# A change to a kernel

A Trainium2 kernel in Tile for eight cores. Each change is traced through the code before it is run; then its result is given, and at the end why.

## The inputs

From the reference program:

~~~python
D_MODEL = 1024
BATCH = 1
SEQ = 512
DEPTH = 2
DA_HEADS = 4
DA_QK_DIM = 64
DA_V_DIM = 2 * DA_QK_DIM
DA_WIDTH = DA_HEADS * DA_V_DIM
Q_BLOCK = 128
HG_HEADS = 4
HG_K = 128
HG_V = 128
HG_KW = HG_HEADS * HG_K
HG_WIDTH = HG_HEADS * HG_V
HG_CHUNK = 64
SG_GROUPS = 8
SG_CHUNK = 128
SG_WIDTH = D_MODEL
SG_GROUP_DIM = SG_WIDTH // SG_GROUPS
REL_BUCKETS = 32
REL_MAX_DIST = 128
D_FF = -(-8 * D_MODEL // (3 * 256)) * 256
N_EVEN = (DEPTH + 1) // 2
N_ODD = DEPTH // 2
EVEN_SPLITS = (DA_WIDTH, DA_WIDTH, DA_WIDTH, HG_KW, HG_KW, HG_KW, HG_WIDTH, HG_WIDTH)
EVEN_IN = sum(EVEN_SPLITS)
ODD_IN = 2 * SG_WIDTH
EPS = 1e-6
kernel_name = 'hybrid_diffattn_hgrn2_sgu_encoder'
_drawn_inputs = setup_float32
def setup_float32(seed: int = 0) -> dict:
    key = jax.random.key(0)
    ks = jax.random.split(key, 22)
    def nrm(k, shape, scale):
        return jax.random.normal(k, shape, jnp.float32) * scale
    return {
        'x': nrm(ks[0], (BATCH, SEQ, D_MODEL), 1.0),
        'rel_bias': nrm(ks[1], (REL_BUCKETS, DA_HEADS), 0.5),
        'norm_mix': 1.0 + nrm(ks[2], (DEPTH, D_MODEL), 0.02),
        'norm_ffn': 1.0 + nrm(ks[3], (DEPTH, D_MODEL), 0.02),
        'norm_final': 1.0 + nrm(ks[4], (D_MODEL,), 0.02),
        'w_in_even': nrm(ks[5], (N_EVEN, D_MODEL, EVEN_IN), D_MODEL ** -0.5),
        'w_out_even': nrm(ks[6], (N_EVEN, DA_WIDTH + HG_WIDTH, D_MODEL), (DA_WIDTH + HG_WIDTH) ** -0.5),
        'lambda_q1': nrm(ks[7], (N_EVEN, DA_QK_DIM), 0.1),
        'lambda_k1': nrm(ks[8], (N_EVEN, DA_QK_DIM), 0.1),
        'lambda_q2': nrm(ks[9], (N_EVEN, DA_QK_DIM), 0.1),
        'lambda_k2': nrm(ks[10], (N_EVEN, DA_QK_DIM), 0.1),
        'da_subln': 1.0 + nrm(ks[11], (N_EVEN, DA_V_DIM), 0.02),
        'hg_lb_fwd': nrm(ks[12], (N_EVEN, HG_KW), 0.1),
        'hg_lb_bwd': nrm(ks[13], (N_EVEN, HG_KW), 0.1),
        'hg_norm': 1.0 + nrm(ks[14], (N_EVEN, HG_V), 0.02),
        'w_in_odd': nrm(ks[15], (N_ODD, D_MODEL, ODD_IN), D_MODEL ** -0.5),
        'sg_norm': 1.0 + nrm(ks[16], (N_ODD, SG_WIDTH), 0.02),
        'sg_w': nrm(ks[17], (N_ODD, SG_GROUPS, SG_CHUNK, SG_CHUNK), SG_CHUNK ** -0.5),
        'sg_b': 1.0 + nrm(ks[18], (N_ODD, SG_GROUPS, SG_CHUNK), 0.1),
        'w_out_odd': nrm(ks[19], (N_ODD, SG_WIDTH, D_MODEL), SG_WIDTH ** -0.5),
        'w_ffn_in': nrm(ks[20], (DEPTH, D_MODEL, 2 * D_FF), D_MODEL ** -0.5),
        'w_ffn_out': nrm(ks[21], (DEPTH, D_FF, D_MODEL), D_FF ** -0.5),
    }
def setup_float32(seed=0):
    import zlib
    import numpy as np
    out = dict(_drawn_inputs(seed))
    spreads = {}
    factors = {'norm_ffn': 3.325,
     'norm_final': 23.544,
     'lambda_q2': 6.661,
     'lambda_k2': 8.0,
     'da_subln': 4.415,
     'hg_norm': 6.483,
     'sg_norm': 106.75,
     'lambda_q1': 64.0,
     'lambda_k1': 64.0,
     'sg_b': 21.487}
    for name, (base, spread) in spreads.items():
        noise = np.random.default_rng([zlib.crc32(name.encode()), seed]).standard_normal(out[name].shape)
        drawn = base * np.exp(spread * noise) if base else spread * noise
        out[name] = __import__('jax').numpy.asarray(drawn.astype(out[name].dtype))
    for name, factor in factors.items():
        out[name] = (out[name] * factor).astype(out[name].dtype)
    return out
def setup_inputs():
    return {k: jnp.asarray(v).astype(jnp.bfloat16) for k, v in setup_float32(0).items()}
~~~

## The kernel

This version passes the check below. Parts that the changes do not touch are left out, as marked.

~~~python
import contextlib
import numpy as np
import ml_dtypes
import concourse.bass as bass
from concourse import mybir
ALL = ("core_a", "core_b", "hbm")
BF = mybir.dt.bfloat16
F32 = mybir.dt.float32
ACT = mybir.ActivationFunctionType
OP = mybir.AluOpType
AX = mybir.AxisListType
G = [list(range(8))]
# ... lines 13 to 22 left out
def _bucket(rel):
# ... lines 24 to 27 left out
    for i, t in enumerate((12, 16, 23, 32, 46, 64, 91)):
        if n < t:
            return base + 8 + i
    return base + 15
def _scan_matrices():
    M = np.zeros((128, NL), np.float32)
    for li, B in enumerate(LEVELS):
        for t in range(128):
            mid = (t // (2 * B)) * 2 * B + B
            if t >= mid:
                M[mid:t + 1, li * 128 + t] = 1
            else:
                M[t + 1:mid, li * 128 + t] = 1
    for t in range(128):
        M[:t + 1, 7 * 128 + t] = 1
        M[t + 1:, 8 * 128 + t] = 1
    return M
def _block_masks():
    m = np.zeros((128, 5, 32), np.float32)
    for li, B in enumerate((8, 4, 2, 1)):
        for j in range(128):
            for i in range(32):
                jj = j % 32
                if jj // (2 * B) == i // (2 * B) and (jj // B) % 2 == 0 and (i // B) % 2 == 1:
                    m[j, li, i] = 1
    for j in range(128):
# ... lines 54 to 59 stand in the diff
    Mr = M.copy()
    for b in range(9):
        Mr[:, b * 128:(b + 1) * 128] = M[::-1, b * 128:(b + 1) * 128][:, ::-1]
    K = _block_masks()
    Kr = K[::-1, :, ::-1]
    cb = np.zeros((8, 128, CW), np.float32)
    for c in range(8):
        cb[c, :, 0:NL] = M if c % 2 == 0 else Mr
        cb[c, :, NL:NL + 160] = (K if c % 2 == 0 else Kr).reshape(128, 160)
    cs = np.zeros((128, SW), np.float32)
    cs[:, 0:128] = np.eye(128)
    cs[:, 128:256] = np.eye(128)[::-1]
    for b in range(4):
        for p in range(16):
            cs[16 * b + p, 256 + 16 * (3 - b) + p] = 1
            cs[64 + 16 * b + p, 256 + 16 * (3 - b) + p] = 1
    cf = np.zeros((8, 128, 132), np.float32)
    for c in range(8):
        for i in range(128):
            cf[c, i, i % 64] = 1
        cf[c, :, 64:128] = cf[c, :, 0:64]
        cf[c, :, 128] = 1 - c % 2
# ... lines 82 to 92 left out
def kernel(tc, ins, outs):
    nc = tc.nc
    PE, DVE, AC, POOL, SP = nc.tensor, nc.vector, nc.scalar, nc.gpsimd, nc.sync
    out = outs[0][0]
    cb_d, cs_d, cf_d, oh_d = (nc.inline_tensor(a, name=n) for a, n in zip(_constants(), ("k_cb", "k_cs", "k_cf", "k_oh")))
    pid = SP.partition_id()
    par = pid % 2
    head = pid // 2
    x = ins["x"][0]
    with contextlib.ExitStack() as st:
        sb = st.enter_context(tc.sbuf_pool(name="sb", bufs=1))
# ... lines 104 to 112 left out
        tc.keep_in_program_order(AC.preload_act_table_set("natural_log_exp_and_others"))
        cs = sb.tile([128, SW], BF, name="cs")
        AC.dma_start(out=cs[:], in_=cs_d[:, :])
        nrow0 = sb.tile([8, 128], BF, name="nrow0")
        POOL.dma_start(out=nrow0[:], in_=ins["norm_mix"][0].rearrange("(k p) -> k p", p=128))
        nrow = sb.tile([35, 128], BF, name="nrow")
        POOL.dma_start(out=nrow[0:16, :], in_=ins["norm_mix"][:, :].rearrange("l (k p) -> (l k) p", p=128))
        oh = sb.tile([32, 1280], BF, name="oh")
        rb = sb.tile([32, 1], BF, name="rb")
        POOL.dma_start(out=rb[:], in_=ins["rel_bias"][:, :])
        POOL.dma_start(out=nrow[16:32, :], in_=ins["norm_ffn"][:, :].rearrange("l (k p) -> (l k) p", p=128))
        POOL.dma_start(out=nrow[32:33, :], in_=ins["hg_norm"][:, :])
        POOL.dma_start(out=nrow[33:34, :], in_=ins["da_subln"][:, :])
        POOL.dma_start(out=nrow[34:35, :], in_=ins["sg_norm"][:, :])
        lamt = sb.tile([128, 4, 64], BF, name="lamt")
        for i, n in enumerate(("lambda_q1", "lambda_k1", "lambda_q2", "lambda_k2")):
            POOL.dma_start(out=lamt[:, i, :], in_=ins[n][0].partition_broadcast(128))
        xt = []
        xr = x.rearrange("(b p) d -> b p d", p=128)
        for a in range(4):
            t = [par * 3, par + 1, 2 - par, 3 - par * 3][a]
            xa = bg.tile([128, 1024], BF, name=f"x{a}", tag="ev")
            SP.dma_start(out=xa[:], in_=xr[bass.ds(t, 1)].squeeze(0))
            xt.append(xa[:])
        W = ins["w_in_even"][0].rearrange("(k p) n -> p k n", p=128)
        win = sb.tile([128, 8, 896], BF, name="win", tag="win")
        wtok, wch = win[:, :, 0:384], win[:, :, 384:896]
        def load_w(dst, off):
            SP.dma_start(out=dst, in_=W[:, :, bass.ds(off, 128)])
        cb = sb.tile([128, CW], BF, name="cb")
        cf = sb.tile([128, 132], F32, name="cf")
        load_w(wtok[:, :, 0:128], 2048 + par * 512 + head * 128)
        load_w(wch[:, :, 0:128], 1536 + head * 128)
        SP.dma_start(out=cb[:], in_=cb_d[bass.ds(pid, 1)].squeeze(0))
        load_w(wtok[:, :, 128:256], 3072 + head * 128)
        SP.dma_start(out=oh[:], in_=oh_d[:, bass.ds(par * 1280, 1280)])
        SP.dma_start(out=cf[:], in_=cf_d[bass.ds(pid, 1)].squeeze(0))
        load_w(wch[:, :, 128:256], 512 + head * 128)
        load_w(wch[:, :, 256:384], 0 + head * 128)
# ... lines 152 to 177 stand in the diff
        P64, P64b = cs[0:64, 256:320], cs[64:128, 256:320]
        fold, foldp = cf[:, 0:64], cf[:, 0:128]
        m0, m1 = cf[:, 128:129], cf[:, 129:130]
        nlow = sb.tile([2, 1], F32, name="nlow")
        DVE.tensor_scalar(nlow[:], I[0:2, 1:2], -1.0, None, OP.mult)
        halves = sb.tile([128, 3, 3, 128], BF, name="halves")
        half_k, half_q = halves[:, 0], halves[:, 1]
        for l, B in enumerate((64, 32, 16)):
            for z in range(2):
                POOL.memset(halves[:, 2, l].rearrange("p (n z b) -> p n z b", z=2, b=B)[:, :, z], 1.0 - z)
        for i in range(2):
            POOL.tensor_scalar(halves[:, i], halves[:, 2], cf[:, 130 + i:131 + i], cf[:, 129 - i:130 - i], OP.mult, OP.add)
        onesf = sb.tile([64, 128], F32, name="onesf")
        POOL.memset(onesf[:], 1.0)
        nhalf = sb.tile([128, 64], F32, name="nhalf")
        DVE.memset(nhalf[:], -0.5)
        neg1 = sb.tile([128, 1], F32, name="neg1")
        DVE.memset(neg1[:], -1.0)
        ones128 = sb.tile([128, 128], BF, name="ones128")
        DVE.memset(ones128[:], 1.0)
        onesb = ones128[:, 0:1]
        one1 = sb.tile([1, 128], BF, name="one1")
        DVE.memset(one1[:], 1.0)
        def warm(n, r=1):
            w = bank("warm")
            rhs = ones128[:].unsqueeze(1).broadcast_to([128, r, 128])
            for i in range(n):
                tc.keep_in_program_order(PE.matmul(w[:, 0:128 * r].rearrange("p (r t) -> p r t", r=r), lhsT=ones128[:], rhs=rhs, start=True, stop=True))
        def rstd_of(ms, name, eps=True):
            w = ms.shape[-1]
            r = sb.tile([ms.shape[0], w], F32, name=name)
            if eps:
                POOL.tensor_scalar(r[:], ms, EPS, None, OP.add)
                ms = r[:]
            POOL.tensor_tensor(r[:], ms, nhalf[0:ms.shape[0], 0:w], OP.pow)
# ... lines 213 to 215 left out
        def rstd_act(ms, out_, tmp):
            AC.activation(tmp, ms, ACT.Ln, bias=epst[0:ms.shape[0]])
            AC.activation(out_, tmp, ACT.Exp, scale=-0.5)
        def sig(dst, src, n, name, tag=None):
            e = wk.tile([128, n], BF, name=name + "e", tag="sge")
            AC.activation(e[:], src, ACT.Exp, scale=-1.0)
# ... lines 222 to 224 left out
            AC.activation(dst, l[:], ACT.Exp, scale=-1.0)
# ... lines 226 to 228 left out
        PE.transpose(pt[:, 0:8], nrow0[:], I[0:8, 0:8])
# ... lines 230 to 232 left out
        for a in range(4):
# ... lines 234 to 243 left out
            for h in range(2):
                tp = bank("tp")
                for k in range(4):
                    PE.matmul(tp[:, k * 128:(k + 1) * 128], lhsT=xt[a][:, h * 512 + k * 128:h * 512 + (k + 1) * 128], rhs=dr[:], start=True, stop=True)
# ... lines 248 to 256 left out
        payA = sb.tile([128, 8, 4, 16], BF, name="payA")
        payB = sb.tile([128, 8, 4, 16], BF, name="payB")
        pz = bank("pz")
        for a in range(4):
            z = pz[:, a * 128:(a + 1) * 128]
            for k in range(8):
                PE.matmul(z, lhsT=hnT[:, k, a * 128:(a + 1) * 128], rhs=wtok[:, k, 0:128], start=k == 0, stop=k == 7)
        def chan(lo, n, name):
            p = bank(name)
            for k in range(8):
                PE.matmul(p[:, 0:n], lhsT=wch[:, k, lo:lo + 128], rhs=hnT[:, k, 0:n], start=k == 0, stop=k == 7)
            return p
        def tok(lo, tiles, name):
            p = bank(name)
            for a in range(tiles):
                for k in range(8):
                    PE.matmul(p[:, a * 128:(a + 1) * 128], lhsT=hnT[:, k, a * 128:(a + 1) * 128], rhs=wtok[:, k, lo:lo + 128], start=k == 0, stop=k == 7)
# ... lines 274 to 284 left out
        PE.transpose(pt[:, 0:35], nrow[:], I[0:35, 0:35])
        DVE.tensor_copy(gT[:], pt[:, 0:35])
        gmix1, gffn = gT[:, 8:16], [gT[:, 16:24], gT[:, 24:32]]
        hgc = gT[:, 32:33]
        subc = sb.tile([128, 1], F32, name="subc")
        DVE.tensor_scalar(subc[:], gT[:, 33:34], 0.8, None, OP.mult)
        bd = nc.dram_tensor("bd_scr", [1408], BF)
        brow = sb.tile([1, 1408], BF, name="brow", tag="wfo2")
        POOL.memset(brow[:, 1280:1408], 0.0)
        for lo, hi in ((0, 512), (512, 1024), (1024, 1280)):
            pb = bank("pb")
            PE.matmul(pb[0:1, 0:hi - lo], lhsT=rb[:], rhs=oh[:, lo:hi], start=True, stop=True)
            DVE.tensor_copy(brow[:, lo:hi], pb[0:1, 0:hi - lo])
        SP.dma_start(out=bd[:], in_=brow[0])
        hank = sb.tile([128, 5, 128], BF, name="hank")
        bap = bd[:]
        hank_src = bass.AP(bap.tensor, bap.offset, [[1, 128], [256, 5], [1, 128]])
        SP.dma_start(out=hank[:], in_=hank_src)
        xown = sb.tile([128, 512], BF, name="xown")
        xo = x.rearrange("(b r p) (h f) -> r h b p f", b=4, p=16, h=2)
        for h in range(2):
            SP.dma_start(out=xown[64 * h:64 * h + 64, :], in_=xo[bass.ds(pid, 1)].squeeze(0)[h])
# ... lines 307 to 316 stand in the diff
        dq = sb.tile([128, 256], BF, name="dq")
        E = sb.tile([128, 9, 4, 128], BF, name="E", tag="wfo1")
        def decays(c):
            for a in range(4):
                pd = bank2("pd")
                PE.matmul(pd[:, 0:384], lhsT=lT[:, a, :], rhs=MT[:, c * 384:(c + 1) * 384], start=True, stop=True)
                AC.activation(E[:, 3 * c:3 * c + 3, a, :], pd[:, 0:384].rearrange("p (l i) -> p l i", l=3), ACT.Exp, scale=-1.0)
        lz = wk.tile([128, 512], F32, name="lz", tag="sgl")
        AC.activation(lz[:], ez[:], ACT.Ln, bias=1.0)
        fz = wk.tile([128, 512], BF, name="fz", tag="sge")
        AC.activation(fz[:], lz[:], ACT.Exp, scale=-1.0)
        decays(0)
        DVE.tensor_tensor(kk[:].rearrange("p a i -> p (a i)"), ez[:], fz[:], OP.mult)
        kT = sb.tile([128, 512], BF, name="kT", tag="s2")
        tk = bank("tk", BF)
        for a in range(4):
            PE.transpose(tk[:, a * 128:(a + 1) * 128], kk[:, a, :], I)
        DVE.tensor_copy(kT[:], tk[:, 0:512])
        decays(1)
        sq = wk.tile([128, 512], BF, name="sq", tag="act")
        sig(sq[:], pq[:], 512, "sq")
        DVE.tensor_tensor(qT[:], sq[:], pq[:], OP.mult)
# ... lines 339 to 350 left out
        smaj = lambda ap: ap.rearrange("p (b R t) -> p b R t", b=2, R=8)
        km = sb.tile([128, 3, 512], BF, name="km")
        qm = sb.tile([128, 3, 512], BF, name="qm")
        for m_, t_, h_ in ((km, kT, half_k), (qm, qT, half_q)):
            for l in (2, 0, 1):
                (POOL if l == 2 else DVE).tensor_tensor(m_[:, l].rearrange("p (a i) -> p a i", a=4), r4(t_), h_[:, l, :].unsqueeze(1).broadcast_to([128, 4, 128]), OP.mult)
# ... lines 357 to 365 left out
        POOL.tensor_tensor(Kx[:, 7], Ef[:, 8], kT[:], OP.mult)
        DVE.tensor_tensor(Qx[:, 6], Ef[:, 6], qT[:], OP.mult)
        POOL.tensor_tensor(Qx[:, 7], Ef[:, 7], qT[:], OP.mult)
# ... lines 369 to 374 left out
        POOL.tensor_scalar(QX[:, 0, :], xq(7, 2), T32[:, 1:2], None, OP.mult)
        POOL.tensor_scalar(QX[:, 2, :], xq(7, 3), T32[:, 2:3], None, OP.mult)
        POOL.tensor_scalar(QX[:, 1, :], QX[:, 2, :], T32[:, 1:2], None, OP.mult)
        le = sb.tile([128, 2, 64], F32, name="le")
        POOL.tensor_tensor(le[:, 0], lamt[:, 0], lamt[:, 1], OP.mult)
        POOL.tensor_tensor(le[:, 1], lamt[:, 2], lamt[:, 3], OP.mult)
# ... lines 381 to 388 left out
        for qa in range(2):
            es, rs = [], []
            ess.append((es, rs))
# ... lines 392 to 394 left out
            for s in range(2):
                pss = bank("pss")
                P = slice(64 * s, 64 * s + 64)
                PE.matmul(pss[:], lhsT=dq[P, qa * 128:(qa + 1) * 128], rhs=dk[P, :], start=True, stop=False)
                PE.matmul(pss[:], lhsT=J, rhs=hank[:, 1 - qa:5 - qa, :], start=False, stop=True)
# ... lines 400 to 406 left out
                es.append(e)
                rs.append(r)
# ... lines 409 to 413 left out
            dgs.append(dg)
        pat = bank2("pat")
        for a in range(4):
            PE.matmul(pat[:, a * 128:(a + 1) * 128], lhsT=xk(0, a), rhs=xq(0, a), start=a == 0, stop=False, skip_group_check=True)
        for l, B in ((1, 64), (2, 32)):
            for a in range(4):
                for q in range(128 // B):
                    s2 = slice(B * q, B * q + B)
                    c2 = slice(a * 128 + B * q, a * 128 + B * q + B)
                    PE.matmul(pat[s2, c2], lhsT=Kx[:, l, c2], rhs=Qx[:, l, c2], start=False, stop=False, skip_group_check=True)
# ... lines 424 to 427 left out
        for l0, l1 in ((4, 5), (0, 4)):
# ... lines 429 to 431 left out
            for lv in range(l0, l1):
                for a in range(4):
                    for q in range(4):
                        s1 = slice(a * 128 + 32 * q, a * 128 + 32 * q + 32)
                        s2 = slice(32 * q, 32 * q + 32)
                        L, R = (kT[:, s1], qT[:, s1]) if lv == 4 else (Kx[:, 3 + lv, s1], Qx[:, 3 + lv, s1])
                        PE.matmul(vm[s2, lv - l0, a, :], lhsT=L, rhs=R, start=True, stop=True)
            DVE.tensor_tensor(msk[:, l0:l1], vm, masks[:, l0:l1, :].unsqueeze(2).broadcast_to([128, n, 4, 32]), OP.mult)
        for half in range(2):
            pc = bank("pc")
            for i in range(3):
                pr = PAIRS[half * 3 + i]
                PE.matmul(pc[:, i * 128:(i + 1) * 128], lhsT=xk(7, pr[0]), rhs=rhsq[pr], start=True, stop=True)
            AC.activation(attc[:, half * 3:half * 3 + 3, :], pc[:, 0:384].rearrange("p (c i) -> p c i", i=128), ACT.Copy)
        pTs = []
        for qa in range(2):
            es, dg = ess[qa][0], dgs[qa]
            tp = bank("tpp")
            for k in range(4):
                for s_ in range(2):
                    PE.matmul(tp[:, k * 128:(k + 1) * 128], lhsT=es[s_][:, k * 128:(k + 1) * 128], rhs=dg[:, s_], start=s_ == 0, stop=s_ == 1)
            pT = wk.tile([128, 4, 128], BF, name="pT", tag="pT")
            pTs.append(pT)
            for h in range(2):
                H = slice(2 * h, 2 * h + 2)
                src = tp[:].rearrange("p (k q) -> p k q", k=4)[:, H]
                if h == 0:
                    DVE.tensor_copy(pT[:, H], src)
                else:
                    AC.activation(pT[:, H], src, ACT.Copy)
        DVE.tensor_tensor(payA[:, :, 2:4, :].rearrange("p R b t -> p b R t"), smaj(pgs[:]), smaj(sg[:]), OP.mult)
        pa4 = pat[:].rearrange("p (a i) -> p a i", a=4)
        for l in (4, 0, 1, 2, 3):
            for q in range(4):
                s2 = slice(32 * q, 32 * q + 32)
                PE.matmul(pa4[s2, :, s2], lhsT=I[:, s2], rhs=msk[:, l], start=False, stop=l == 3, skip_group_check=True)
# ... lines 468 to 470 left out
        for b in range(4):
            o_ = po[:, b * 128:(b + 1) * 128]
            for a in range(b):
                PE.matmul(o_, lhsT=itok[:, a, :], rhs=attc[:, PAIRS.index((a, b)), :], start=a == 0, stop=False)
            PE.matmul(o_, lhsT=itok[:, b, :], rhs=attT[:, b, :], start=b == 0, stop=True)
        DVE.tensor_copy(payB[:, :, 0:2, :].rearrange("p R b t -> p b R t"), smaj(po[:, 0:256]))
        AC.activation(payB[:, :, 2:4, :].rearrange("p R b t -> p b R t"), smaj(po[:, 256:512]), ACT.Copy)
        for qa in range(2):
            pv = bank2("pv")
            for k in range(4):
                PE.matmul(pv[:, 0:128], lhsT=vtok[:, k, :], rhs=pTs[qa][:, k, :], start=k == 0, stop=k == 3)
            DVE.tensor_copy(payA[:, :, qa, :], pv[:, 0:128].rearrange("p (R t) -> p R t", R=8))
        for p, _ in reversed(pools):
# ... lines 484 to 488 left out
        fl = lambda t: t[:].rearrange("p R b t -> p R (b t)")
        with tc.collective(replica_groups=G, shared_outs=[gA[:], gB[:]], sems=2) as cc:
            ra, rb_ = cc.sems
            i1 = cc.remote_dma_broadcast_einops(fl(gB), fl(payB), remote_sem=rb_, rearrange="R p S f -> S p R f")
            i2 = cc.remote_dma_broadcast_einops(fl(gA), fl(payA), remote_sem=ra, rearrange="R p S f -> S p R f")
            cc.wait_inc(rb_, i1, acquire=[gB[:]])
            cc.wait_inc(ra, i2, acquire=[gA[:]])
        oT = sb.tile([128, 8, 64], BF, name="oT")
        b4 = lambda ap: ap.rearrange("p h (b t) -> p h b t", b=4)
        def rev(ap):
# ... lines 499 to 501 left out
            return bass.AP(ap.tensor, ap.offset + st_ * (n - 1), d)
# ... lines 503 to 512 left out
        for u in range(2):
            tc.keep_in_program_order(AC.activation(b4(sqo[:, 0:256].rearrange("p (h t) -> p h t", h=4))[:, :, 2 * u:2 * u + 2, :], src_a[u], ACT.Square))
# ... lines 515 to 522 left out
        for u, src, gc in both:
            U = slice(256 * u, 256 * u + 256)
            PE.matmul(pso[u][:, 0:256], lhsT=ones128[:], rhs=sqo[:, U], start=True, stop=True)
            tc.keep_in_program_order(AC.activation(rso[:, U], pso[u][:, 0:256], ACT.Ln, scale=1.0 / 128, bias=epst[:]))
        for u, src, gc in both:
            U = slice(256 * u, 256 * u + 256)
            tc.keep_in_program_order(AC.activation(rsb[:, U], rso[:, U], ACT.Exp, scale=-0.5))
            DVE.scalar_tensor_tensor(oT[:, 4 * u:4 * u + 4, :].rearrange("p h t -> p (h t)"), src[:].rearrange("p h t -> p (h t)"), gc, rsb[:, U], OP.mult, OP.mult)
        def proj_begin(res):
            ps_ = [bank("op0"), bank("op1")]
            for u in range(2):
                for i, r in enumerate(res):
                    PE.matmul(ps_[u][:, 0:256], lhsT=I, rhs=r[:, 256 * u:256 * u + 256], start=i == 0, stop=False, skip_group_check=True)
            return ps_
        def proj_steps(p, steps, last, after0=None, between=None):
            n = len(steps)
            def one(i, u):
                l, w = steps[i]
                for h in range(2):
                    PE.matmul(p[u][64 * h:64 * h + 64, 0:256], lhsT=l, rhs=w[:, 512 * h + 256 * u:512 * h + 256 * u + 256], start=False, stop=last and i == n - 1, skip_group_check=True)
            if last:
                for u in range(2):
                    for i in range(n):
                        one(i, u)
                        if u == 1 and between is not None and i in (n // 2 - 1, n // 2 + 1):
                            between(int(i > n // 2))
                    if u == 0 and after0 is not None:
                        after0()
            else:
                for i in range(n):
                    for u in range(2):
                        one(i, u)
        def square_sum(p, name):
            junk = wk.tile([128, 512], BF, name=name + "j", tag="junk")
            s = sb.tile([128, 2], F32, name=name + "s")
            for u in range(2):
                AC.activation(junk[:, 256 * u:256 * u + 256], p[u][:, 0:256], ACT.Square, scale=1.0 / 32, accum_out=s[:, u:u + 1])
            pp = bank("rpp")
            for u in range(2):
                tc.keep_in_program_order(PE.matmul(pp[:, 0:1], lhsT=foldp, rhs=s[:, u:u + 1], start=u == 0, stop=u == 1))
            return pp[:, 0:1]
        class Spread:
            def __init__(self, p, name, g):
                self.p, self.name, self.gv = p, name, g.rearrange("p (h j) -> p j h", h=2)
                self.hi = wk.tile([128, 512], BF, name=name + "hi", tag="hi")
                self.mine = wk.tile([128, 4, 128], BF, name=name + "m", tag="mine")
            def evac(self, u):
                for j in (2 * u, 2 * u + 1):
                    c0 = 128 * (j % 2)
                    tc.keep_in_program_order(DVE.tensor_copy(self.hi[:, 128 * j:128 * j + 128], self.p[u][:, c0:c0 + 128]))
            def turn(self, j):
# ... lines 574 to 593 stand in the diff
                name = self.name
                pp = square_sum(self.p, name)
# ... lines 596 to 602 stand in the diff
                pp = bank("npp")
                tc.keep_in_program_order(PE.matmul(pp[0:2, 0:64], lhsT=onesf[:, 0:2], rhs=sd[:], start=True, stop=True))
                h = sb.tile([2, 64], BF, name=name + "rh")
                DVE.tensor_copy(h[:], pp[0:2, 0:64])
# ... lines 607 to 623 stand in the diff
                pp = bank("npp")
                tc.keep_in_program_order(PE.matmul(pp[:, 0:64], lhsT=onesf[0:64], rhs=sd[:], start=True, stop=True))
# ... lines 626 to 635 stand in the diff
            proj_steps(p, steps, True, after0=lambda: sp.evac(0), between=sp.turn)
# ... lines 637 to 685 stand in the diff
                    for gu in range(2):
                        for h in range(2):
                            mm(tiles(banks[2 * c + gu][:]), lhsT=W[:, j + 4 * h, 352 * gu + 128 * c:352 * gu + 128 * c + 128], rhs=piece(ev, j, h), start=j == 0 and h == 0, stop=j == 3 and h == 1)
# ... lines 689 to 695 stand in the diff
                for z in range(2):
                    for g in range(2):
                        b0 = 64 * z + 32 * g
                        mm(tiles(banks[5][b0:b0 + 32, 0:256]), lhsT=W[:, j + 4 * h, 352 * g + 320:352 * g + 352], rhs=piece(ev, j, h)[:, 4 * z:4 * z + 4], start=i == 0, stop=i == 7)
            for i, (j, h) in enumerate(JH):
                for g in range(2):
                    mm(tiles(banks[4][64 * g:64 * g + 64, :]), lhsT=W[:, j + 4 * h, 352 * g + 256:352 * g + 320], rhs=piece(ev, j, h), start=i == 0, stop=i == 7)
            raf = ra[:].rearrange("p R t -> p (R t)")
            p = None
            for c in range(3):
                m = 96 if c == 2 else 128
                pg, pu = banks[2 * c], banks[2 * c + 1]
                t = wk.tile([128, 512], F32, name="ft", tag="ft")
                tu = wk.tile([128, 512], BF, name="tu", tag="tu")
                def scaled(dst, src, r_):
                    tc.keep_in_program_order(DVE.tensor_tensor(dst, src, r_, OP.mult))
                if c == 2:
                    for z in range(2):
                        Z = slice(256 * z, 256 * z + 256)
                        for q, dst in enumerate((t, tu)):
                            b0 = 64 * z + 32 * q
                            scaled(dst[64:96, Z], pu[b0:b0 + 32, 0:256], raf[b0:b0 + 32, Z])
                n = 64 if c == 2 else 128
                scaled(t[0:n, :], pg[0:n, :], raf[0:n, :])
                sl = wk.tile([128, 512], BF, name="sl", tag="sl")
                AC.activation(sl[0:m, :], t[0:m, :], ACT.Silu)
                src = (pg, slice(64, 128)) if c == 2 else (pu, slice(0, 128))
                scaled(tu[0:n, :], src[0][src[1], :], raf[src[1], :])
# ... lines 724 to 737 stand in the diff
                    return proj_spread(p, steps, *nxt)
                else:
                    proj_steps(p, steps, True)
            return p
        sgw = sb.tile([128, 128], BF, name="sgw")
        POOL.dma_start(out=sgw[:], in_=ins["sg_w"][0, 0])
        sgb = sb.tile([1, 128], BF, name="sgb")
        POOL.dma_start(out=sgb[:], in_=ins["sg_b"][0])
        gfin = sb.tile([128, 512], BF, name="gfin")
        for h in range(2):
            POOL.dma_start(out=gfin[64 * h:64 * h + 64, :], in_=ins["norm_final"][512 * h:512 * h + 512].partition_broadcast(64))
        swT = sb.tile([128, 128], BF, name="swT")
# ... lines 750 to 770 stand in the diff
        ur_ = wk.tile([128, 512], F32, name="ur_", tag="ft")
        tc.keep_in_program_order(DVE.tensor_tensor(N4(vr_[:]), N4(pvv[:]), nat(ra[:]), OP.mult))
        AC.activation(vT[:], vr_[:], ACT.Gelu)
        tc.keep_in_program_order(AC.preload_act_table_set("natural_log_exp_and_others"))
        vq = wk.tile([128, 512], BF, name="vq", tag="hn")
        tc.keep_in_program_order(DVE.tensor_tensor(vq[:], vT[:], vT[:], OP.mult))
        vts = wk.tile([128, 512], BF, name="vts", tag="xc")
        tc.keep_in_program_order(DVE.tensor_scalar(vts[:], vT[:], gT[:, 34:35], None, OP.mult))
        pss_ = bank("pvs")
        for b in range(4):
            PE.matmul(pss_[:, b:b + 1], lhsT=vq[:, b * 128:(b + 1) * 128], rhs=onesb, start=True, stop=True)
        vss = sb.tile([128, 4], F32, name="vss")
        tc.keep_in_program_order(DVE.tensor_copy(vss[:], pss_[:, 0:4]))
        pvt = bank("pvt", BF)
        for b in range(4):
            PE.transpose(pvt[:, b * 128:(b + 1) * 128], vts[:, b * 128:(b + 1) * 128], I)
        warm(7, 4)
        vg = sb.tile([128, 4, 128], BF, name="vg", tag="s2")
# ... lines 789 to 800 stand in the diff
        AC.activation(vs1[:], vs1[:], ACT.Ln, scale=1.0 / 1024, bias=epst[:])
        tc.keep_in_program_order(AC.activation(vr[:], vs1[:], ACT.Exp, scale=-0.5))
        tc.keep_in_program_order(AC.activation(uT[:], ur_[:], ACT.Gelu))
        pgt = bank("pgate")
        PE.matmul(pgt[:].rearrange("c (b p) -> c b p", b=4), lhsT=one1[:, 0:128], rhs=sgb[:].unsqueeze(1).broadcast_to([1, 4, 128]), start=True, stop=False, skip_group_check=True)
        for b in range(4):
            vn = wk.tile([128, 128], BF, name="vn", tag="vn")
            DVE.tensor_scalar(vn[:], vg[:, b, :], vr[:, b:b + 1], None, OP.mult)
            PE.matmul(pgt[:, b * 128:(b + 1) * 128], lhsT=vn[:], rhs=swT[:], start=False, stop=b == 3, skip_group_check=True)
        warm(6, 4)
# ... lines 811 to 823 stand in the diff
        pgf = wk.tile([128, 512], F32, name="pgf", tag="ft")
        for u in range(2):
            U = slice(256 * u, 256 * u + 256)
            DVE.tensor_tensor(pgf[:, U], p[u][:, 0:256], gfin[:, U], OP.mult)
        r = sb.tile([128, 2], F32, name="fr")
        rstd_act(pp, r[:, 0:1], r[:, 1:2])
        hn = wk.tile([128, 512], BF, name="hnf", tag="hi")
        fin = sb.tile([128, 8, 512], BF, name="fin", tag="hn")
        ov = out.rearrange("(b R p) (h f) -> h b p R f", b=4, R=8, h=2)
        with tc.collective(replica_groups=G, shared_outs=[fin[0:64], fin[64:128]], sems=2) as cc:
            incs = []
            for h in range(2):
                H = slice(64 * h, 64 * h + 64)
                if h == 0:
                    DVE.tensor_scalar(hn[H], pgf[H], r[H, 0:1], None, OP.mult)
                else:
                    AC.activation(hn[H], pgf[H], ACT.Copy, scale=r[H, 0:1])
                incs.append(cc.remote_dma_broadcast_einops(fin[H], hn[H], remote_sem=cc.sems[h], repeat="R p f -> S p R f"))
            for h in range(2):
                cc.wait_inc(cc.sems[h], incs[h], acquire=[fin[64 * h:64 * h + 64]])
        for h in range(2):
            for b in range(4):
                r0 = 64 * h + 16 * b
                (SP, AC)[b % 2].dma_start(out=ov[h, b], in_=fin[r0:r0 + 16])
~~~

## The check

Each version is built for the chip and then run in the instruction-level simulator with its race detector on. The run must end, and the outputs must be finite and agree with the reference within bounds. A version can fail by a data race, a semaphore race, a deadlock, NaN or inf, wrong values, a read of memory that it has not written, or a refusal by the build. The simulator fills memory that was never written with NaN and refuses most reads of bytes that still belong to an earlier tile. Tile gives a tile its slot at its first write; tiles of one tag take their slots in the order in which the code first writes them, while other ready work may be reordered; a deadlock over slots is found when the kernel is built. The race detector takes semaphore waits and drains, with what follows from them, as order. Queue order serves between TensorE's matmuls and transposes, except in the row-tile case below; on another engine it does not order a compute instruction's write after an earlier compute instruction's read, whatever the distance. It also counts as data races, when nothing orders them, two engines on one PSUM bank and 32-partition quadrant, reads included; two matmuls from different row tiles of one tiling mode into one bank and quadrant; and two Pool instructions in which different Q7 cores both read or both write the same 16 partitions, the cores being counted from each operand's start partition. A wait on an engine's compute instruction covers its earlier compute instructions. Most reads of SBUF or PSUM bytes last written under another tensor's name are refused, padding included.

## Change 1, to the kernel above

~~~diff
--- before.py
+++ after.py
@@ -54,6 +54,7 @@
         m[j, 4, j % 32] = 1
     return m
 CW = NL + 160
+PRE = 7
 SW = 128 + 128 + 64
 def _constants():
     M = _scan_matrices()
@@ -152,26 +153,45 @@
         load_w(wtok[:, :, 256:384], 1024 + head * 128)
         load_w(wch[:, :, 384:512], 3584 + head * 128)
         wfi = [None, None]
-        def load_wfi(l, gate=None, part=(0, 2)):
-            if wfi[l] is None:
-                wfi[l] = sb.tile([128, 8, 704], BF, name=f"wfi{l}", tag=("wfi", "win")[l])
-            w = wfi[l]
+        wts, queue, after_entry = {}, [], []
+        def weight(name, shape, tag):
+            if name not in wts:
+                wts[name] = sb.tile(shape, BF, name=name, tag=tag)
+            return wts[name]
+        def enqueue(cost, name, shape, tag, part, src):
+            queue.append((cost, lambda: part(weight(name, shape, tag)), src, name))
+        def wfi_pieces(l):
             Wf = ins["w_ffn_in"][l].rearrange("(k p) n -> p k n", p=128)
-            for h in range(*part):
-                if gate is not None and h == part[0]:
-                    tc.keep_in_program_order(POOL.tensor_copy(w[0:1, 0, 352 * h:352 * h + 1], gate))
-                tc.keep_in_program_order(SP.dma_start(out=w[:, :, 352 * h:352 * h + 352], in_=Wf[:, :, bass.ds(pid * 352 + 2816 * h, 352)]))
-        wfo = [[None] * 3, [None] * 3]
-        def load_wfo(l, c, gate=None, part=(0, 4)):
+            for h in range(2):
+                for q in range(2):
+                    enqueue(1.1, f"wfi{l}", [128, 8, 704], ("wfi", "win")[l], lambda w, h=h, q=q: w[:, 4 * q:4 * q + 4, 352 * h:352 * h + 352],
+                            Wf[:, 4 * q:4 * q + 4, bass.ds(pid * 352 + 2816 * h, 352)])
+        def wfo_pieces(l, c):
             m = 96 if c == 2 else 128
-            if wfo[l][c] is None:
-                wfo[l][c] = sb.tile([128, 8, 1024], BF, name=f"wfo{l}{c}", tag=f"wfo{c}")
-            w = wfo[l][c]
             Wo = ins["w_ffn_out"][l].rearrange("(r f) n -> f r n", r=8)
-            for q in range(*part):
-                if gate is not None and q == part[0]:
-                    tc.keep_in_program_order(POOL.tensor_copy(w[0:1, 2 * q, 0:1], gate))
-                tc.keep_in_program_order(SP.dma_start(out=w[0:m, 2 * q:2 * q + 2], in_=Wo[c * 128:c * 128 + m, 2 * q:2 * q + 2]))
+            for q in range(8):
+                enqueue(0.6 if c == 2 else 0.8, f"wfo{l}{c}", [128, 8, 1024], f"wfo{c}", lambda w, q=q: w[0:m, q:q + 1], Wo[c * 128:c * 128 + m, q:q + 1])
+        def slot(budget, gate=None):
+            first = gate is not None
+            while queue and queue[0][0] <= budget + 0.01:
+                cost, part, src, _ = queue.pop(0)
+                budget -= cost
+                dst = part()
+                if first:
+                    tc.keep_in_program_order(POOL.tensor_copy(dst[0:1, 0, 0:1], gate))
+                    first = False
+                tc.keep_in_program_order(SP.dma_start(out=dst, in_=src))
+        def ensure(name, gate):
+            left = [i for i, e in enumerate(queue) if e[3] == name]
+            if left:
+                slot(sum(e[0] for e in queue[:left[-1] + 1]), gate)
+        @contextlib.contextmanager
+        def collective(**kw):
+            with tc.collective(replica_groups=G, **kw) as cc:
+                for f in after_entry:
+                    slot(*f)
+                after_entry.clear()
+                yield cc
         MT = cb[:, 0:NL]
         masks = cb[:, NL:NL + 160].rearrange("p (l i) -> p l i", i=32)
         I, J = cs[:, 0:128], cs[:, 128:256]
@@ -307,10 +327,19 @@
         woe = sb.tile([128, 8, 1024], BF, name="woe", tag="wo")
         for q in range(2):
             SP.dma_start(out=woe[:, 4 * q:4 * q + 4], in_=ins["w_out_even"][0].rearrange("(k p) n -> p k n", p=128)[:, 4 * q:4 * q + 4])
-        load_wfi(0)
-        wuv = sb.tile([128, 8, 256], BF, name="wuv")
         Wd = ins["w_in_odd"][0].rearrange("(k p) n -> p k n", p=128)
-        load_wfo(0, 0, part=(0, 3))
+        wfi_pieces(0)
+        for c in range(3):
+            wfo_pieces(0, c)
+        for o in (128, 0):
+            for q in range(2):
+                enqueue(0.73, "wuv", [128, 8, 256], "wuv", lambda w, o=o, q=q: w[:, 4 * q:4 * q + 4, o:o + 128], Wd[:, 4 * q:4 * q + 4, bass.ds(pid * 128 + 8 * o, 128)])
+        for q in range(8):
+            enqueue(0.8, "woo", [128, 8, 1024], "wo", lambda w, q=q: w[:, q:q + 1], ins["w_out_odd"][0].rearrange("(k p) n -> p k n", p=128)[:, q:q + 1])
+        wfi_pieces(1)
+        for c in range(3):
+            wfo_pieces(1, c)
+        slot(4.4 + PRE * 0.8)
         r4 = lambda t: t[:].rearrange("p (a i) -> p a i", a=4)
         qT = sb.tile([128, 512], BF, name="qT", tag="s0")
         dk = sb.tile([128, 512], BF, name="dk", tag="s1")
@@ -574,20 +603,21 @@
                 ptr = bank(f"gt{j}", BF)
                 PE.transpose(ptr[:, 0:128], self.hi[:, 128 * j:128 * j + 128], I)
                 tc.keep_in_program_order(DVE.tensor_tensor(self.mine[:, j, :].rearrange("p (h t) -> p h t", h=2), ptr[:, 0:128].rearrange("p (h t) -> p h t", h=2), self.gv[:, j, :].unsqueeze(2).broadcast_to([128, 2, 64]), OP.mult))
-            def send(self, loads):
+            def send(self, now, later):
                 name, mine = self.name, self.mine
                 self.evac(1)
                 self.turn(2)
                 self.turn(3)
                 ev = [bg.tile([128, 8, 128], BF, name=f"{name}e{q}", tag="ev") for q in range(4)]
-                with tc.collective(replica_groups=G, shared_outs=[e[:] for e in ev], sems=4) as cc:
+                with collective(shared_outs=[e[:] for e in ev], sems=4) as cc:
                     incs = []
                     for q in range(4):
                         if q == 3:
-                            loads(mine[0:1, 3, 0:1])
+                            slot(now, mine[0:1, 3, 0:1])
                         incs.append(cc.remote_dma_broadcast_einops(ev[q][:], mine[:, q, :], remote_sem=cc.sems[q], repeat="R p f -> S p R f"))
                     for q in range(4):
                         cc.wait_inc(cc.sems[q], incs[q], acquire=[ev[q][:]])
+                after_entry.append((later, mine[0:1, 3, 0:1]))
                 warm(2, 4)
                 return (self.hi,), ev
             def norm(self):
@@ -596,7 +626,7 @@
                 s2 = sb.tile([128, 1], F32, name=name + "q")
                 tc.keep_in_program_order(DVE.tensor_scalar(s2[:], pp, EPS, None, OP.add))
                 self.r1 = rstd_of(s2[:], name + "t", eps=False)
-            def send_row(self, loads):
+            def send_row(self, now, later):
                 name = self.name
                 sd = sb.tile([64, 64], F32, name=name + "sd")
                 DVE.tensor_scalar(sd[:], fold[0:64], self.r1[0:64], None, OP.mult)
@@ -607,17 +637,18 @@
                 r = sb.tile([2, 64], BF, name=name + "r")
                 DVE.scalar_tensor_tensor(r[:], h[:], nlow[:], pp[0:2, 0:64], OP.mult, OP.add)
                 self.rows = wk.tile([2, 8, 64], BF, name=name + "rw", tag="sgl")
-                with tc.collective(replica_groups=G, shared_outs=[self.rows[:]], sems=1) as cc:
+                with collective(shared_outs=[self.rows[:]], sems=1) as cc:
+                    slot(now, r[0:1, 0:1])
                     inc = cc.remote_dma_broadcast_einops(self.rows[:], r[:], remote_sem=cc.sems[0], repeat="R p f -> S p R f")
-                    loads(r[0:1, 0:1])
                     cc.wait_inc(cc.sems[0], inc, acquire=[self.rows[:]])
+                after_entry.append((later, r[0:1, 0:1]))
             def spread_row(self):
                 pp = bank("rap")
                 tc.keep_in_program_order(PE.matmul(pp[:].rearrange("p (R t) -> p R t", R=8), lhsT=ones128[0:2, :], rhs=self.rows[:], start=True, stop=True))
                 ra = sb.tile([128, 8, 64], F32, name=self.name + "ra", tag="ra")
                 AC.activation(ra[:].rearrange("p R t -> p (R t)"), pp[:], ACT.Copy)
                 return ra
-            def send_rstd(self, loads):
+            def send_rstd(self, now, later):
                 name = self.name
                 sd = sb.tile([64, 64], F32, name=name + "sd")
                 DVE.tensor_scalar(sd[:], fold[0:64], self.r1[0:64], None, OP.mult)
@@ -626,10 +657,11 @@
                 r = sb.tile([128, 64], F32, name=name + "r")
                 DVE.tensor_copy(r[:], pp[:, 0:64])
                 ra = sb.tile([128, 8, 64], F32, name=name + "ra", tag="ra")
-                with tc.collective(replica_groups=G, shared_outs=[ra[:]], sems=1) as cc:
+                with collective(shared_outs=[ra[:]], sems=1) as cc:
                     inc = cc.remote_dma_broadcast_einops(ra[:], r[:], remote_sem=cc.sems[0], repeat="R p f -> S p R f")
-                    loads(r[0:1, 0:1])
+                    slot(now, r[0:1, 0:1])
                     cc.wait_inc(cc.sems[0], inc, acquire=[ra[:]])
+                after_entry.append((later, r[0:1, 0:1]))
                 return ra
         def proj_spread(p, steps, name, g):
             sp = Spread(p, name, g)
@@ -637,49 +669,14 @@
             return sp
         def piece(ev, j, h):
             return ev[j][:, :, 64 * h:64 * h + 64]
-        woo = [None]
-        def load_woo(gate, part):
-            if woo[0] is None:
-                woo[0] = sb.tile([128, 8, 1024], BF, name="woo", tag="wo")
-            for q in range(*part):
-                if q == part[0]:
-                    tc.keep_in_program_order(POOL.tensor_copy(woo[0][0:1, 2 * q, 0:1], gate))
-                tc.keep_in_program_order(SP.dma_start(out=woo[0][:, 2 * q:2 * q + 2], in_=ins["w_out_odd"][0].rearrange("(k p) n -> p k n", p=128)[:, 2 * q:2 * q + 2]))
-        def load_wuv(o, gate):
-            tc.keep_in_program_order(POOL.tensor_copy(wuv[0:1, 0, o:o + 1], gate))
-            tc.keep_in_program_order(SP.dma_start(out=wuv[:, :, o:o + 128], in_=Wd[:, :, bass.ds(pid * 128 + 8 * o, 128)]))
         def ffn(l, sp, nxt):
-            def loads_e(g):
-                if l == 0:
-                    load_wfo(0, 1, gate=g, part=(2, 4))
-                else:
-                    load_wfo(1, 0, gate=g, part=(1, 3))
-            def loads_r(g):
-                if l == 0:
-                    load_wfo(0, 2, gate=g)
-                else:
-                    load_wfo(1, 0, gate=g, part=(3, 4))
-                    load_wfo(1, 1, gate=g, part=(0, 2))
-            def loads_act(c, g):
-                if l == 0:
-                    if c == 0:
-                        load_wuv(128, g)
-                    elif c == 1:
-                        load_wuv(0, g)
-                        load_woo(g, (0, 1))
-                    else:
-                        load_woo(g, (1, 3))
-                elif c == 0:
-                    load_wfo(1, 1, gate=g, part=(2, 4))
-                elif c == 1:
-                    load_wfo(1, 2, gate=g, part=(2, 4))
-            res, ev = sp.send(loads_e)
-            tc.keep_in_program_order(AC.preload_act_table_set("silu_and_others"))
+            res, ev = sp.send(3.2, 0)
+            ensure(f"wfi{l}", ones128[0:1, 0:1])
             banks = [bank(f"f{i}") for i in range(6)]
             def mm(*a, **k):
                 tc.keep_in_program_order(PE.matmul(*a, skip_group_check=True, **k))
             tiles = lambda t: t.rearrange("m (R t) -> m R t", t=64)
-            W = wfi[l]
+            W = wts[f"wfi{l}"]
             JH = [(j, h) for j in range(4) for h in range(2)]
             for c in range(2):
                 for j in range(4):
@@ -689,7 +686,7 @@
                         if c == 0 and j == 0 and gu == 0:
                             sp.norm()
                     if c == 0 and j == 1:
-                        sp.send_row(loads_r)
+                        sp.send_row(0.8, 4.8)
                     if c == 1 and j == 0:
                         ra = sp.spread_row()
             for i, (j, h) in enumerate(JH):
@@ -724,14 +721,16 @@
                 act = wk.tile([128, 512], BF, name="act", tag="act")
                 tc.keep_in_program_order(DVE.tensor_tensor(act[0:m, :], tu[0:m, :], sl[0:m, :], OP.mult))
                 ga = sb.tile([128, 8, 64], BF, name=f"ga{c}", tag=f"s{5 + c}")
-                with tc.collective(replica_groups=G, shared_outs=[ga[0:m]], sems=1) as cc:
+                with collective(shared_outs=[ga[0:m]], sems=1) as cc:
                     (recv,) = cc.sems
                     inc = cc.remote_dma_broadcast_einops(ga[0:m], act[0:m, :].rearrange("p (R t) -> p R t", R=8), remote_sem=recv, rearrange="R p S f -> S p R f")
-                    loads_act(c, act[0:1, 0:1])
+                    slot(0.8 if c < 2 or l == 0 else 9, act[0:1, 0:1])
                     cc.wait_inc(recv, inc, acquire=[ga[0:m]])
+                after_entry.append(((2.2, 0.8, 2.4)[c], act[0:1, 0:1]))
+                ensure(f"wfo{l}{c}", act[0:1, 0:1])
                 if c == 0:
                     p = proj_begin(res)
-                steps = [(ga[0:m, R, :], wfo[l][c][0:m, R, :]) for R in range(8)]
+                steps = [(ga[0:m, R, :], wts[f"wfo{l}{c}"][0:m, R, :]) for R in range(8)]
                 if c < 2:
                     proj_steps(p, steps, False)
                 elif nxt is not None:
@@ -750,21 +749,21 @@
         pt = bank("psw", BF)
         PE.transpose(pt[:, 0:128], sgw[:], I)
         DVE.tensor_copy(swT[:], pt[:, 0:128])
-        load_wfo(0, 0, gate=payA[0:1, 0, 0, 0:1], part=(3, 4))
-        load_wfo(0, 1, gate=payA[0:1, 0, 0, 0:1], part=(0, 2))
+        slot(0.8 * (12 - PRE), payA[0:1, 0, 0, 0:1])
         p = proj_begin([xown])
         sp = proj_spread(p, [(oT[:, k, :], woe[:, k, :]) for k in (4, 5, 6, 7, 0, 1, 2, 3)], "fa_", gffn[0])
         sp = ffn(0, sp, ("od_", gmix1))
-        res, ev = sp.send(lambda g: load_woo(g, (3, 4)))
+        res, ev = sp.send(0, 0)
+        ensure("wuv", ones128[0:1, 0:1])
         nat = lambda ap: ap.rearrange("p R (b t) -> p b R t", b=4)
         N4 = lambda ap: ap.rearrange("p (b R t) -> p b R t", b=4, R=8)
         pvv, puu = bank("pvv"), bank("puu")
         sp.norm()
         for v, j in ((1, 0), (0, 0), (1, 1), (1, 2), (1, 3), (0, 1), (0, 2), (0, 3)):
             if v and j == 1:
-                ra = sp.send_rstd(lambda g: (load_wfo(1, 0, gate=g, part=(0, 1)), load_wfo(1, 2, gate=g, part=(0, 1))))
+                ra = sp.send_rstd(0.8, 1.6)
             for h in range(2):
-                tc.keep_in_program_order(PE.matmul(N4((puu, pvv)[v][:]), lhsT=wuv[:, j + 4 * h, 128 * v:128 * v + 128], rhs=nat(piece(ev, j, h)), start=j == 0 and h == 0, stop=j == 3 and h == 1))
+                tc.keep_in_program_order(PE.matmul(N4((puu, pvv)[v][:]), lhsT=wts["wuv"][:, j + 4 * h, 128 * v:128 * v + 128], rhs=nat(piece(ev, j, h)), start=j == 0 and h == 0, stop=j == 3 and h == 1))
         vT = sb.tile([128, 512], BF, name="vT", tag="s0")
         uT = sb.tile([128, 512], BF, name="uT", tag="s1")
         vr_ = wk.tile([128, 512], F32, name="vr_", tag="ft")
@@ -789,12 +788,12 @@
         DVE.tensor_copy(vg[:], pvt[:, 0:512].rearrange("p (b c) -> p b c", b=4))
         tc.keep_in_program_order(DVE.tensor_tensor(N4(ur_[:]), N4(puu[:]), nat(ra[:]), OP.mult))
         vsa = sb.tile([128, 8, 4], F32, name="vsa")
-        with tc.collective(replica_groups=G, shared_outs=[vsa[:]], sems=1) as cc:
+        with collective(shared_outs=[vsa[:]], sems=1) as cc:
             (recv,) = cc.sems
             inc = cc.remote_dma_broadcast_einops(vsa[:], vss[:], remote_sem=recv, repeat="R p f -> S p R f")
-            load_wfi(1, gate=vss[0:1, 0:1], part=(0, 1))
-            load_wfo(1, 2, gate=vss[0:1, 0:1], part=(1, 2))
+            slot(0.8, vss[0:1, 0:1])
             cc.wait_inc(recv, inc, acquire=[vsa[:]])
+        after_entry.append((2.2, vss[0:1, 0:1]))
         vs1 = sb.tile([128, 4], F32, name="vs1")
         DVE.tensor_reduce(vs1[:], vsa[:].rearrange("p R b -> p b R"), AX.X, OP.add)
         vr = sb.tile([128, 4], F32, name="vr")
@@ -811,13 +810,15 @@
         gpay = sb.tile([128, 8, 64], BF, name="gpay", tag="s3")
         DVE.tensor_tensor(nat(gpay[:]), N4(pgt[:]), N4(uT[:]), OP.mult)
         ggot = sb.tile([128, 8, 64], BF, name="ggot", tag="s4")
-        with tc.collective(replica_groups=G, shared_outs=[ggot[:]], sems=1) as cc:
+        with collective(shared_outs=[ggot[:]], sems=1) as cc:
             (recv,) = cc.sems
             inc = cc.remote_dma_broadcast_einops(ggot[:], gpay[:], remote_sem=recv, rearrange="R p S f -> S p R f")
-            load_wfi(1, gate=gpay[0:1, 0, 0:1], part=(1, 2))
+            slot(1.1, gpay[0:1, 0, 0:1])
             cc.wait_inc(recv, inc, acquire=[ggot[:]])
+        after_entry.append((1.1, gpay[0:1, 0, 0:1]))
+        ensure("woo", gpay[0:1, 0, 0:1])
         p = proj_begin(res)
-        sp = proj_spread(p, [(ggot[:, k, :], woo[0][:, k, :]) for k in range(8)], "fb_", gffn[1])
+        sp = proj_spread(p, [(ggot[:, k, :], wts["woo"][:, k, :]) for k in range(8)], "fb_", gffn[1])
         p = ffn(1, sp, None)
         tc.keep_in_program_order(AC.preload_act_table_set("natural_log_exp_and_others"))
         pp = square_sum(p, "fin")
~~~

### Trace

1. The hunks, in order.
   - The constant `PRE = 7` is added.
   - `load_wfi` and `load_wfo` become a FIFO `queue` of pieces with `weight`, `slot`, `ensure` and a wrapper `collective`. Tags: wfi, win, wfo0 to wfo2, wuv, wo.
   - Queue filling and a first `slot(4.4 + PRE * 0.8)` replace the early loads.
   - `send`, `send_row` and `send_rstd` take two budgets and append to `after_entry`.
   - `ffn` loses its `loads_*` helpers and the silu table preload, and reads `wts[...]`.
   - The payA-gated loads become `slot(0.8 * (12 - PRE), ...)`.
   - The wuv, vsa, ggot and woo places use slots and `ensure`.

2. Closures. Each `enqueue` call has its own `name, shape, tag, part`. The inner lambdas bind `h=h, q=q`, `o=o, q=q` or `q=q` alone, and `m` belongs to one `wfo_pieces(l, c)` call. So `part()` gives the right slice when popped late.

3. Shapes.
   - wfi piece: `w[:, 4 * q:4 * q + 4, 352 * h:352 * h + 352]` is [128,4,352], as its source is. Two h by two q cover [128,8,704].
   - wfo piece: [m,1,1024], source rows `c*128 : c*128+m`; eight cover R=0..7.
   - wuv: o=128 and o=0, each in two halves of four k. The column is `pid*128 + 8*o`, so 1024 higher for o=128, as the removed code had it.
   - woo: eight [128,1,1024] pieces.
   - The gate target `dst[0:1, 0, 0:1]` is [1,1] in all of these, and it lies in SBUF, which Pool may write.

4. Is every weight written before its first read? The queue is run by hand.
   - First slot, budget 10.0: four wfi0 (4.4) and seven wfo00 (5.6).
   - payA slot, 4.0: wfo00[7], wfo01[0..3].
   - fa_ send at q=3, 3.2: wfo01[4..7]. `ensure("wfi0")` finds nothing left. `later` is 0.
   - send_row: entry 0 pops nothing; 0.8 pops wfo02[0], 0.2 remaining.
   - c=0: entry 4.8 pops wfo02[1..7] (4.2); 0.6+0.01 does not reach 0.73. Then 0.8 pops wuv[0].
   - c=1: entry 2.2 pops wuv[1..3] (2.19). Then 0.8 pops woo[0].
   - c=2: entry 0.8 pops woo[1]; then 0.8 pops woo[2].

   In ffn 0, wfo00, wfo01 and wfo02 are all issued before their `proj_steps`.

5. The second half of the queue.
   - od_ send: entry 2.4 pops woo[3..5]; q=3 has budget 0. All wuv pieces are out, so `ensure("wuv")` does nothing.
   - send_rstd: 0.8 pops woo[6].
   - vsa: entry 1.6 pops woo[7]; 0.8 left is below 1.1. Its own 0.8 pops nothing.
   - ggot: entry 2.2 pops wfi1[0..1]; 1.1 pops wfi1[2].
   - fb_ send: entry 1.1 pops wfi1[3]; 3.2 pops wfo10[0..3].
   - send_row: 0.8 pops wfo10[4].
   - c=0: entry 4.8 pops wfo10[5..7] and wfo11[0..2]; 0.8 pops wfo11[3].
   - c=1: entry 2.2 pops wfo11[4..5]; 0.8 pops wfo11[6]; `ensure("wfo11")` pops wfo11[7].
   - c=2: entry 0.8 pops wfo12[0]; budget 9 pops the other seven (4.2).

   The queue ends empty, and float drift stays far below the 0.01 margin. The unprocessed last `after_entry` item therefore loses nothing.

6. Is a shared slot claimed before the code reads its old tenant for the last time? That would be a cycle if that read needed the new load.
   - woo takes "wo" at ffn 0, c=1; woe was read by the fa_ projection earlier.
   - wfi1 takes "win" at ggot; the last `wtok`/`wch` reads are in the input projections.
   - wfo01 takes E's slot at the payA slot, after the first exchange; the "wfo2" slot goes to wfo02 in send_row.
   - wfo10, wfo11 and wfo12 follow ffn 0's `proj_steps`.

   In each case the old readers come earlier and need nothing from the new load, so the release is reachable.

7. Only the first piece of a slot is gated. Does an ungated first write, such as wfo01[0] or wfo11[0], race with the old tile's readers? The gate copy only delays the load. Release of the old tile by all its accessors is Tile's own dependency, and it holds for an SP DMA write as for a Pool write. For the gated piece, copy then DMA is a write after write on the same tile, which is tracked too.

8. The late gates: `after_entry` reads a tile at the next collective's entry. Has it been replaced by then?
   - `mine` has `later` 0 in every send, so no copy is made.
   - `r` and `vss` carry their own names.
   - `gpay` has tag "s3"; nothing printed between ggot and fb_ send rewrites that tag.
   - `act` is the risky one: c=1 first writes a new `act` tile by DVE, then the wrapper's entry reads the c=0 tile: `POOL.tensor_copy(dst[0:1, 0, 0:1], gate)`.

9. With two slots for "act", c=0 and c=1 coexist, and c=2 reuses c=0's slot after that Pool copy, which stands earlier. With one slot, DVE would wait for the Pool copy, which needs only the c=0 tile, its target and earlier Pool work; none of that needs the new `act`. It stalls only if program order is kept across engines. The count of `wk` stands in the left-out lines 104 to 112. The `pTs` loop keeps two "pT" tiles of `wk` alive at once, which points to two. No printed line closes a cycle here.

10. Does an entry slot block its own exchange? Pool copies now precede the remote DMA of ga, vsa and ggot. Their targets' old tenants finished in earlier stages (step 6), and their gates were produced before the previous exchange. None waits on the exchange being entered. In send_row the copy reads `r`, ready locally.

11. The silu preload is removed. The Trainium skill's ScalarE page says that a function missing from the active set gives wrong results, but that a back-end pass puts a load before every activation that needs one. The Gelu activations also have no printed gelu preload. So this costs time only.

12. Pool neighbours: the gate copies all write partition 0 and read partition 0, so the same Q7 core serves source and target. No PSUM operand is involved. The F32 gates (`vss`, `r` in send_rstd) are cast by the copy. Weight tiles keep their sizes and tags, so there is no SBUF growth.

13. Forecast: no fault was followed to a failure. The riskiest new access is the late read of the c=0 `act` tile, closed by tile release covering that Pool copy and by the copy's independence of the new tile. The remaining doubt is the unseen buffer count.

Verdict before the run: it passes the check (chance of passing: 80 in 100).

### Result

The version passed the check.

## Why change 1 passed

A near version read memory that it had not written, or went out of bounds:

~~~text
concourse.bass_interp.WorkerFailure: Worker process crashed during simulation: 1 (exit code 1), 2 (exit code 1), 3 (exit code 1), 4 (exit code 1), 5 (exit code 1), 6 (exit code 1), 7 (exit code 1), 8 (exit code 1)
Worker 1 raised RuntimeError: Attempt to read data for sbuf tensor wfo11_1669 (id: 205) accessed memory that's potentially conflicting with
- wfo01_934 (line 159, id: 119)
(The other workers' errors are in this exception's `raised`, and on stderr.)
~~~

From that version to this one:

~~~diff
--- before.py
+++ after.py
@@ -160,5 +160,5 @@
             return wts[name]
         def enqueue(cost, name, shape, tag, part, src):
-            queue.append((cost, lambda: part(weight(name, shape, tag)), src))
+            queue.append((cost, lambda: part(weight(name, shape, tag)), src, name))
         def wfi_pieces(l):
             Wf = ins["w_ffn_in"][l].rearrange("(k p) n -> p k n", p=128)
@@ -175,5 +175,5 @@
             first = gate is not None
             while queue and queue[0][0] <= budget + 0.01:
-                cost, part, src = queue.pop(0)
+                cost, part, src, _ = queue.pop(0)
                 budget -= cost
                 dst = part()
@@ -182,4 +182,8 @@
                     first = False
                 tc.keep_in_program_order(SP.dma_start(out=dst, in_=src))
+        def ensure(name, gate):
+            left = [i for i, e in enumerate(queue) if e[3] == name]
+            if left:
+                slot(sum(e[0] for e in queue[:left[-1] + 1]), gate)
         @contextlib.contextmanager
         def collective(**kw):
@@ -668,4 +672,5 @@
         def ffn(l, sp, nxt):
             res, ev = sp.send(3.2, 0)
+            ensure(f"wfi{l}", ones128[0:1, 0:1])
             banks = [bank(f"f{i}") for i in range(6)]
             def mm(*a, **k):
@@ -723,4 +728,5 @@
                     cc.wait_inc(recv, inc, acquire=[ga[0:m]])
                 after_entry.append(((2.2, 0.8, 2.4)[c], act[0:1, 0:1]))
+                ensure(f"wfo{l}{c}", act[0:1, 0:1])
                 if c == 0:
                     p = proj_begin(res)
@@ -749,4 +755,5 @@
         sp = ffn(0, sp, ("od_", gmix1))
         res, ev = sp.send(0, 0)
+        ensure("wuv", ones128[0:1, 0:1])
         nat = lambda ap: ap.rearrange("p R (b t) -> p b R t", b=4)
         N4 = lambda ap: ap.rearrange("p (b R t) -> p b R t", b=4, R=8)
@@ -810,4 +817,5 @@
             cc.wait_inc(recv, inc, acquire=[ggot[:]])
         after_entry.append((1.1, gpay[0:1, 0, 0:1]))
+        ensure("woo", gpay[0:1, 0, 0:1])
         p = proj_begin(res)
         sp = proj_spread(p, [(ggot[:, k, :], wts["woo"][:, k, :]) for k in range(8)], "fb_", gffn[1])
~~~

The change is most fragile in its budget accounting: a weight row can still be in `queue` when its matmul is traced. Tile orders a read only after the writes that the code makes before it, so a row whose DMA is traced after the read is still unwritten at the read.

In the second feed-forward the queue comes closest. After the exchange of `ggot`, one `wfi1` piece and all of `wfo10`, `wfo11` and `wfo12` are left. The `fb_` send takes `wfi1`'s last piece on entry (1.1) and four `wfo10` pieces (3.2); `send_row` takes one (0.8). At c=0, 4.8 takes `wfo10[5..7]` and `wfo11[0..2]`, and 0.8 takes `wfo11[3]`. At c=1, 2.2 takes two pieces, leaving 0.6, and 0.8 takes `wfo11[6]`. Piece 7 remains, while `steps` reads R=0..7. `ensure(f"wfo{l}{c}", act[0:1, 0:1])` issues it just before that.

The near version differs only by the name field and the `ensure` lines. There piece 7 would be popped on entry at c=2, after c=1's `proj_steps`. Its message fits: a read of `wfo11` meets bytes that still belong to `wfo01`, the earlier tile of tag "wfo1". By the count, R=7 is the only row of `wfo11` still unwritten at that read; the message names only the tiles. The rule comes from the check's text and the message.

The trace in hindsight. Step 5 decided it: its count for c=1 ends with "`ensure("wfo11")` pops wfo11[7]", and a recount of the whole queue agrees. In that count this is the sole `ensure` call that issues anything. Step 13 ranked the late read of the c=0 `act` tile as the riskiest access and did not single out this row, though step 5 had closed it.



Step 9 rested on left-out lines: it guessed two slots for "act" from the `pTs` loop. The pass settles that no slot deadlock arises there, but does not show the count. Step 11 relied on the back end for Silu's table load; the pass shows right values in the simulator but does not show that load, and no run on a chip is given.

To carry over. When loads move into a budgeted queue, run the budgets by hand up to each weight's first read, and check that a line such as `ensure` drains the remaining pieces before that read is traced.
